# A change to a kernel

A Trainium2 kernel in raw Bass. Each change is traced through the code before it is run; then its result is given, and at the end why.

## The inputs

From the reference program:

~~~python
D_MODEL = 2048
BATCH = 1
SEQ = 256
DEPTH = 1
MIX_WIDTH = D_MODEL
ATTN_WIDTH = MIX_WIDTH // 2
REC_WIDTH = MIX_WIDTH - ATTN_WIDTH
N_ATTN_HEADS = 8
V_HEAD_DIM = ATTN_WIDTH // N_ATTN_HEADS
QK_NOPE_DIM = 128
QK_ROPE_DIM = 64
QK_HEAD_DIM = QK_NOPE_DIM + QK_ROPE_DIM
Q_LORA_RANK = 512
KV_LORA_RANK = 256
ROPE_THETA = 10000.0
Q_BLOCK = 128
N_REC_HEADS = 8
REC_HEAD_DIM = REC_WIDTH // N_REC_HEADS
CONV_WIDTH = 4
LRU_C = 8.0
N_PEER_HEADS = 8
PEER_TOPK = 16
N_KEYS = 128
N_EXPERTS = N_KEYS * N_KEYS
PEER_QUERY_DIM = 256
PEER_HALF = PEER_QUERY_DIM // 2
TOKEN_CHUNK = 128
EPS = 1e-6
OFF_CQ = 0
OFF_CKV = OFF_CQ + Q_LORA_RANK
OFF_KR = OFF_CKV + KV_LORA_RANK
OFF_XR = OFF_KR + QK_ROPE_DIM
OFF_YG = OFF_XR + REC_WIDTH
IN_COLS = OFF_YG + REC_WIDTH
DEPTH_2 = 2
CTX_LEN = 256
GRID_W = 64
POOL_WINDOWS = (2, 4, 8, 16)
POOL_W = D_MODEL // 2
POOL_GROUP = POOL_W // len(POOL_WINDOWS)
CONV_W = D_MODEL // 2
CONV_K = 3
EVEN_IN = 2 * POOL_W + 4 * CONV_W
HG_DK = 128
def setup_inputs(seed=0):
    out = dict(first_inputs(seed))
    for name, value in second_inputs(seed + 1).items():
        if name != "x":
            out[name + "_2"] = value
    return out
def setup_inputs(seed=0):
    import zlib
    import numpy as np
    out = dict(_drawn_inputs(seed))
    spreads = {}
    factors = {'b_rgate': 4.283,
     'ffn_norm_g': 6.446,
     'ctx_2': 3.838,
     'c_ctx_2': 4.805,
     'ada_b_2': 4.229,
     'post_g_2': 3.686,
     'ev_pool_scale_2': 4.089,
     'ev_conv_b_2': 25.399,
     'od_onorm_g_2': 5.823,
     'lb_logits_2': 3.789}
    for name, (base, spread) in spreads.items():
        noise = np.random.default_rng([zlib.crc32(name.encode()), seed]).standard_normal(out[name].shape)
        drawn = base * np.exp(spread * noise) if base else spread * noise
        out[name] = __import__('jax').numpy.asarray(drawn.astype(out[name].dtype))
    for name, factor in factors.items():
        out[name] = (out[name] * factor).astype(out[name].dtype)
    return out
~~~

## The kernel

This version passes the check below. Parts that the changes do not touch are left out, as marked.

~~~python
import math
from contextlib import ExitStack
import numpy as np
import concourse.bass as bass
import concourse.mybir as mybir
ALU = mybir.AluOpType
ACT = mybir.ActivationFunctionType
AX = mybir.AxisListType
F32 = mybir.dt.float32
F32R = mybir.dt.float32r
I32 = mybir.dt.int32
U32 = mybir.dt.uint32
BF16 = mybir.dt.bfloat16
P = 128
D = 2048
KT = D // P
# ... lines 17 to 19 left out
COLS = 2048
RAW, HI = 4, 2
# ... lines 22 to 32 left out
HALF = TILES // 2
WINDOWS = (2, 4, 8, 16)
GRID_W = 64
HG = 16
CH = 64
SEGMENTS = [
# ... lines 39 to 48 stand in the diff
_done = {"pool": 0, "dve": 0, "raw": 0}
for _name, _count, _kind in SEGMENTS:
    BASE[_name], KIND[_name], RANK[_name] = _n, _kind, _done[_kind]
    _n += _count
    _done[_kind] += _count
CHUNKS = _n
PV_PARTS = [("mix_g", 16), ("q_g", 4), ("kv_g", 2), ("conv_w", 32), ("conv_b", 8), ("b_rg", 8),
            ("b_ig", 8), ("lam", 8), ("attn_g", 8), ("rec_g", 8), ("ffn_g", 16), ("pre_g", 32),
            ("ada_b", 64), ("pool_scale", 8), ("conv2_w", 24), ("conv2_b", 8), ("onorm", 16),
# ... lines 58 to 64 left out
CN_PARTS = [("ident", P), ("ones", P), ("iota", P), ("iota16", 16), ("causal", P), ("inv_freq", 32),
            ("sel_lat", P), ("sel_ctx", P), ("sel2", 2)]
CN = {}
_n = 0
for _name, _count in CN_PARTS:
    CN[_name] = (_n, _n + _count)
    _n += _count
# ... lines 72 to 82 stand in the diff
_c1 = 6.28125
_c2 = float(np.float32(round((_two_pi - _c1) * 2 ** 21) / 2 ** 21))
TWO_PI = (_c1, _c2, _two_pi - _c1 - _c2)
PI_BELOW = 3.1415925
NORM_KINDS = ("ss", "ms", "sqrt", "diag", "turned", "full", "hi", "lo")
NORMS = [("n1", (2, 1, 1, 2, 16, 16, 4, 4)), ("recx", (0, 0, 0, 0, 0, 8, 2, 2)),
         ("cq", (4, 2, 1, 4, 6, 6, 3, 3)), ("ao", (2, 1, 1, 2, 8, 8, 2, 2)),
         ("n2", (2, 1, 1, 2, 16, 16, 4, 4)), ("q", (0, 0, 0, 0, 0, 16, 4, 4)),
         ("n3", (4, 1, 1, 4, 16, 16, 4, 4)), ("p0", (4, 1, 1, 0, 0, 0, 0, 0)),
         ("n4", (4, 1, 1, 4, 16, 16, 4, 4)), ("p1", (2, 1, 1, 0, 0, 0, 0, 0))]
NORM_BASE = {key: {kind: sum(c[k] for _, c in NORMS[:n]) for k, kind in enumerate(NORM_KINDS)}
             for n, (key, _) in enumerate(NORMS)}
class Own:
    def __init__(self, eng, label, sem):
        self.eng, self.label, self.sem = eng, label, sem
        self.count, self.turn, self.per, self.begin = {}, None, {}, {}
    def __call__(self, ins, tell=None):
# ... lines 100 to 102 left out
        self.eng.wait_ge(self.sem(name), n if self.turn is None else self.turn * self.per[name] + n)
# ... lines 104 to 112 left out
def build(nc, d, out):
    ctx = ExitStack()
    with ctx:
# ... lines 116 to 118 left out
        def sem(name):
            if name not in sems:
                sems[name] = ctx.enter_context(nc.semaphore(name))
            return sems[name]
# ... lines 123 to 127 left out
        raw = [sb(f"raw{i}", COLS) for i in range(RAW)]
# ... lines 129 to 139 left out
        ps = [ctx.enter_context(nc.psum_tensor(f"ps{i}", [P, 512], F32)) for i in range(8)]
        scratch = nc.dram_tensor("latent_spill", (P, TT * D), F32, kind="Internal").ap()
        def pv(name, k=0, n=None):
            a, b = PV[name]
            return params[:, a + k:(a + k + n if n else b)]
        def cn(name):
            a, b = CN[name]
            return consts[:, a:b]
# ... lines 148 to 155 left out
        RES_AT, X_AT = 0, TT * D
        res = at(RES_AT, TT * D).rearrange("p (t d) -> p t d", t=TT)
# ... lines 158 to 164 left out
        def wait_landed(eng, i, turn=None, step=0):
            v = 16 * (i // RAW + 1)
            eng.wait_ge(landed[i % RAW], v if turn is None else turn * (16 * step // RAW) + v)
# ... lines 168 to 175 left out
        def wait_product(eng, seg, c, turn=None, step=0):
            v = BASE[seg] + c + 1
            eng.wait_ge(used, v if turn is None else turn * step + v)
        def norm_wait(eng, key, kind, n):
            eng.wait_ge(sem("norm_" + kind), NORM_BASE[key][kind] + n)
# ... lines 181 to 188 left out
        def act_part(act, i, turn=None, step=0):
            if i >= LAST or kind_of(i) == "raw":
                return
            wait_landed(act, i, turn, step)
            before = i - HI
            while turn is None and before >= 0 and kind_of(before) == "raw":
                before -= HI
            if before >= 0:
                act.wait_ge(used, before + 1 if turn is None else turn * step + before + 1)
            act.activation(hi[i % HI][:, :], raw[i % RAW][:, :], ACT.Copy).then_inc(hi_by_act, 1)
# ... lines 199 to 208 left out
        def rejoin(eng, key):
            met[key] = met.get(key, 0) + 1
            eng.drain().then_inc(meet, 1)
            eng.wait_ge(meet, 3 * met[key])
        def channel_product(pe, seg, c, dst, X, n, turn=None, step=0, kt=KT, off=0, last=True, first=0):
# ... lines 214 to 242 left out
        X = operand(S)
# ... lines 244 to 260 left out
        def act_setup(act, own):
# ... lines 262 to 264 left out
            act.dma_start(gqk[:, 0:192], d["q_head_g"].broadcast_to([P, 192])).then_inc(par_in, 16)
            act.dma_start(gqk[:, 192:384], d["k_head_g"].broadcast_to([P, 192])).then_inc(par_in, 16)
            act.dma_start(res, d["x"].rearrange("(t p) d -> p t d", p=P)).then_inc(x_in, 16)
# ... lines 268 to 280 left out
        def dve_setup(dve, own):
            own(dve.memset(xr[:, :, 0:3], 0.0))
            dve.wait_ge(par_in, 80)
            lam = pv("lam")
            own(dve.tensor_scalar(relu_lam, lam, -1.0, 0.0, ALU.mult, ALU.max))
            own(dve.scalar_tensor_tensor(sp[:, 0:8], lam, -1.0, lam, ALU.mult, ALU.max), "negated_lam")
            lb = pv("lb").rearrange("p (d l h) -> p d l h", d=2, l=3)
# ... lines 288 to 312 left out
            for t in range(TT):
                own(dve.tensor_scalar(angle[:, t * 32:t * 32 + 32], cn("inv_freq"), pos[:, t:t + 1], None, ALU.mult))
            own(dve.tensor_scalar(turn_, angle, 1.0 / (2 * math.pi), ROUND, ALU.mult, ALU.add))
            own(dve.tensor_scalar(turn_, turn_, -ROUND, None, ALU.add))
            for part in TWO_PI:
                own(dve.scalar_tensor_tensor(angle, turn_, -part, angle, ALU.mult, ALU.add))
# ... lines 319 to 331 stand in the diff
                norm_wait(act, key, "full", group * (g + 1))
                ks = slice(off + g * group, off + (g + 1) * group)
                act.activation(X[0][:, ks, 0:n], X[2][:, ks, 0:n], ACT.Copy).then_inc(sem("norm_hi"), 1)
        def dve_lo(dve, key, X, n, g, group, off=0):
            norm_wait(dve, key, "hi", g + 1)
            ks = slice(off + g * group, off + (g + 1) * group)
            dve.tensor_tensor(X[1][:, ks, 0:n], X[2][:, ks, 0:n], X[0][:, ks, 0:n].bitcast(F32),
                              ALU.subtract).then_inc(sem("norm_lo"), 1)
        def dve_rms(dve, own, key, T, width=D, cols_at=0):
            c = slice(cols_at, cols_at + T)
            norm_wait(dve, key, "ss", T)
            own(dve.tensor_scalar(ss[:, c], ss[:, c], 1.0 / width, EPS, ALU.mult, ALU.add), "norm_ms")
            norm_wait(dve, key, "sqrt", 1)
            own(dve.reciprocal(rs[:, c], rs[:, c]))
        def dve_diag(dve, own, key, T, cols_at=0):
            for t in range(T):
                own(dve.tensor_scalar(diag[:, t, :], ident, rs[:, cols_at + t:cols_at + t + 1], None, ALU.mult),
                    "norm_diag")
        def dve_norm(dve, own, key, T, n, scale, bias, kts=KT, group=4, off=0, X=None, span=None):
            X = X or operand(n)
            for k in range(kts):
                norm_wait(dve, key, "turned", k + 1)
                for lo_, hi_, j in (span or ((0, n, 0),)):
                    b = bias(k, j) if bias else 0.0
                    mm = dve.tensor_scalar(X[2][:, off + k, lo_:hi_], ps[k % 8][:, lo_:hi_], scale(k, j), b,
                                           ALU.mult, ALU.add)
                mm.then_inc(sem("norm_full"), 1)
                if k % group == group - 1 and k >= group:
                    dve_lo(dve, key, X, n, k // group - 1, group, off)
            dve_lo(dve, key, X, n, kts // group - 1, group, off)
        def pe_norm(pe, key, tiles, kts=KT):
            norm_wait(pe, key, "diag", len(tiles))
            for k in range(kts):
                if k >= 8:
                    norm_wait(pe, key, "full", k - 7)
                for t, tile in enumerate(tiles):
                    mm = pe.matmul(ps[k % 8][:, t * P:(t + 1) * P], tile(k), diag[:, t, :], start=True, stop=True)
                mm.then_inc(sem("norm_turned"), 1)
        res_tiles = [lambda k, t=t: res[:, t, k * P:(k + 1) * P] for t in range(TT)]
        def pe_in(pe):
            for c in range(8):
# ... lines 373 to 375 left out
                for k in range(2):
                    for t in range(TT):
                        for j in range(2):
                            cs = slice(k * CQW + j * half, k * CQW + (j + 1) * half)
                            ts = slice(t * P, (t + 1) * P)
                            for q, (a, b) in enumerate(((X[0], w[0]), (X[1], w[0]), (X[0], wl))):
# ... lines 382 to 384 left out
            for c in range(16):
                if c >= 4:
                    pe.wait_ge(sem("xr_kept" if c - 4 < 8 else "yg_kept"), (c - 4) % 8 + 1)
                channel_product(pe, "in_ch", c, ps[4 + c % 4][:, 0:S], X, S)
# ... lines 389 to 396 left out
        def act_in(act, own):
            for c in range(16):
                act_part(act, BASE["in_tok"] + c + HI)
            for c in range(8, 16):
                act_part(act, BASE["in_ch"] + c + HI)
                wait_product(act, "in_ch", c)
                act.activation(yg[:, (c - 8) * S:(c - 7) * S], ps[4 + c % 4][:, 0:S], ACT.Gelu).then_inc(sem("yg_kept"), 1)
        rows = at(36864, 1024).rearrange("p (b n) -> p b n", b=2)
        ada_cols = cols(128)
        sc2 = silu_c.rearrange("p (s k) -> p k s", s=2)
        def ada_product(pe, g, bank):
            for c in range(4):
                w, _ = take(pe, *ADA_AT[4 * g + c])
                for k in range(4):
                    mm = pe.matmul(bank[0:2, :], sc2[:, 4 * c + k, :], w[:, k * 512:(k + 1) * 512],
                                   start=c == 0 and k == 0, stop=c == 3 and k == 3)
                mm.then_inc(used, 1)
        def ada_row(act, g, bank):
            wait_product(act, *ADA_AT[4 * g + 3])
            if g >= 2:
                act.wait_ge(sem("spread"), g - 1)
            act.activation(rows[0:2, g % 2, :], bank[0:2, :], ACT.Copy).then_inc(sem("row_kept"), 1)
        def ada_spread(pe, g, bank):
            pe.wait_ge(sem("row_kept"), g + 1)
            for j in range(4):
# ... lines 422 to 430 stand in the diff
        eight = lambda b: b.rearrange("p (h n) -> p h n", h=RH)
        def dve_rec(dve, own):
            xc = eight(xcf)
            for h in range(RH):
                own(dve.tensor_scalar(xc[:, h, :], xr[:, h, 0:S], pv("conv_w", h, 1), pv("conv_b", h, 1), ALU.mult, ALU.add))
                for j in range(1, 4):
                    own(dve.scalar_tensor_tensor(xc[:, h, :], xr[:, h, j:j + S], pv("conv_w", 8 * j + h, 1),
# ... lines 438 to 444 left out
            dve.wait_ge(sem("mult"), 1)
# ... lines 446 to 455 left out
            for h in range(RH):
                dve.scalar_tensor_tensor(X[2][:, 8 + h, :], eight(r_buf)[:, h, :], pv("rec_g", h, 1), rb,
                                         ALU.mult, ALU.mult).then_inc(sem("norm_full"), 1)
            for g in range(2):
                dve_lo(dve, "recx", X, S, g, 4, 8)
        def act_rec(act, own):
            ada_row(act, 0, ps[0])
            act_part(act, BASE["gates"])
            act.wait_ge(sem("conv"), RH)
            own(act.activation(XCo[0], eight(xcf), ACT.Copy), "xc_hi")
            ada_row(act, 1, ps[1])
            for g in range(2):
                ada_columns(act, g, ps[g])
            wait_product(act, "gates", 0)
            for h in range(RH):
                own(act.activation(eight(r_buf)[:, h, :], ps[h][:, 0:S], ACT.Sigmoid, bias=pv("b_rg", h, 1)))
# ... lines 472 to 490 left out
        def pe_rec(pe):
# ... lines 492 to 495 left out
            pe.wait_ge(sem("cols_kept"), 2)
# ... lines 497 to 505 left out
            for g, bank in ((2, 1), (3, 2), (4, 3), (5, 6)):
                pe.wait_ge(sem("gates_read"), bank + 1)
# ... lines 508 to 544 left out
        def act_attn(act, own):
# ... lines 546 to 556 left out
            for o in range(14):
# ... lines 558 to 562 left out
                act.activation(dst, ps[o % 8][:, :], ACT.Copy).then_inc(sem("qkv_kept"), 1)
# ... lines 564 to 571 left out
            for b in range(8):
                act.wait_ge(sem("turned_n"), b + 1)
                dst = QTn if b < 4 else KTn
                act.activation(dst[:, 2 * (b % 4):2 * (b % 4) + 2, :], ps[(2 * b) % 8][:, :].rearrange("p (h n) -> p h n", h=2),
                               ACT.Copy).then_inc(sem("kept_n"), 1)
            for h in range(NH):
# ... lines 578 to 586 left out
                act.activation(PT[:, b, :], ps[2 + b][:, 0:384], ACT.Copy).then_inc(sem("probs_kept"), 1)
# ... lines 588 to 593 left out
        def dve_attn(dve, own):
# ... lines 595 to 600 left out
            dve_norm(dve, own, "cq", 2, S, lambda k, j: pv("q_g", k, 1) if k < 4 else pv("kv_g", k - 4, 1), None,
                     kts=6, group=2, X=CQo)
# ... lines 603 to 629 left out
            dve.sem_inc(sem("q_ready"), 1)
# ... lines 631 to 643 left out
            def scores(h):
# ... lines 645 to 654 left out
                dve.sem_inc(sem("neg_max"), 1)
# ... lines 656 to 670 left out
        def pe_attn(pe):
# ... lines 672 to 683 left out
            for c in range(2):
                w = take(pe, "ukv", c)
                wl = w[1][:, :]
                for j in range(2):
                    for t in range(TT):
                        o = 6 + (2 * c + j) * 2 + t
                        if o == 7:
                            pe.wait_ge(sem("cols_kept"), 7)
# ... lines 692 to 704 left out
            for b in range(8):
                src = Q if b < 4 else K
                if b == 3:
                    pe.wait_ge(sem("cols_kept"), 9)
# ... lines 709 to 715 left out
                for part in range(2):
                    bank = ps[(2 * b + part) % 8]
# ... lines 718 to 728 left out
            def scores(h):
                bank = ps[h % 2]
# ... lines 731 to 738 left out
            def weighted(h):
# ... lines 740 to 749 left out
                bank = ps[4 + b]
# ... lines 751 to 753 left out
                pe.matmul(bank[:, VD:2 * VD], PT[:, b, 256:384], v(1), start=False, stop=True).then_inc(sem("attn_pv"), 1)
# ... lines 755 to 764 left out
        def pe_out(pe, seg, Xo, T, key):
            for n in range(4):
                for c in range(4):
                    if c == 0 and (n + 1) * T > 8:
                        pe.wait_ge(sem(key), (n + 1) * T - 8)
# ... lines 770 to 809 left out
        def act_query(act, own):
            for g in range(4):
# ... lines 812 to 815 left out
                act.activation(QO[0][:, ks, :], QO[2][:, ks, :], ACT.Copy).then_inc(sem("norm_hi"), 1)
            wait_product(act, "keys", 0)
            for b in range(0, 8, 2):
                act.activation(scr[:, 4 * b:4 * b + 4, :], ps[b][:, :].rearrange("p (k n) -> p k n", k=4),
                               ACT.Copy).then_inc(sem("scr_kept"), 1)
        def dve_query(dve, own):
            for c in range(KT):
                wait_product(dve, "wq", c)
# ... lines 824 to 838 left out
        def dve_top(dve, own):
# ... lines 840 to 846 left out
            for t in range(TT):
                own(dve.tensor_tensor(cand5[:, t], tk5[:, :, 0, t, :].unsqueeze(3).broadcast_to(four),
                                      tk5[:, :, 1, t, :].unsqueeze(2).broadcast_to(four), ALU.add))
# ... lines 850 to 853 left out
            own(dve.tensor_tensor(gv3, tv3, tv3[:, :, 0:1].broadcast_to([P, 16, 16]), ALU.subtract), "top_shifted")
# ... lines 855 to 859 left out
            for a in range(2):
                own(dve.tensor_tensor(eq3, cn("iota16").unsqueeze(1).broadcast_to([P, 256, 16]),
                                      pij[:, 256 * a:256 * a + 256].unsqueeze(2).broadcast_to([P, 256, 16]), ALU.is_equal))
                for t in range(TT):
                    own(dve.tensor_tensor(eq5[:, t], eq5[:, t], ix5[:, :, a, t, :].unsqueeze(2).broadcast_to(four), ALU.mult))
                own(dve.tensor_reduce(e12[:, 256 * a:256 * a + 256], eq3, AX.X, ALU.add))
            dve.wait_ge(sem("top_exp"), 1)
            own(dve.tensor_reduce(sume, gv3, AX.X, ALU.add))
            own(dve.reciprocal(sume, sume))
            own(dve.tensor_tensor(gv3, gv3, sume.unsqueeze(2).broadcast_to([P, 16, 16]), ALU.mult), "pairs_ready")
            dve.wait_ge(sem("pairs_turned"), 1)
            own(dve.tensor_copy(et[:, 0:2, :], ps[3][:, :].rearrange("p (a n) -> p a n", a=2)))
            rest = at(36096, S)
            own(dve.tensor_copy(rest, ps[6][:, 0:S]))
            for a in range(3):
                own(dve.tensor_copy(gate3[:, a, :], rest))
                if a < 2:
# ... lines 877 to 888 stand in the diff
                            pe.transpose(ps[3][:, (2 * a + t) * P:(2 * a + t + 1) * P], e12[:, (2 * a + t) * P:(2 * a + t + 1) * P], ident)
                    for t in range(TT):
                        mm = pe.transpose(ps[6][:, t * P:(t + 1) * P], gv[:, t * P:(t + 1) * P], ident)
# ... lines 892 to 943 stand in the diff
        Gf = at(12288, HALF * S)
        BATCH, HOTS = 4, 4
        BY_POOL = BATCH - 1
        hot2 = [a.bitcast(BF16).rearrange("p (t n) -> p t n", t=BATCH) for a in
                (diag_at[:, 0:256], diag_at[:, 256:512], gqk_sb[:, 0:256], at(37248, 256))]
        hot1 = at(35712, 1536).bitcast(BF16).rearrange("p (b t a n) -> p b t a n", b=HOTS, t=BATCH, a=3)
# ... lines 950 to 952 left out
        def batches(eng, part, half):
            for n in range(PEELED):
                part(n, None)
            with eng.Fori(0, (BATCHES - PEELED) // TURN) as j:
                for n in range(PEELED, PEELED + TURN):
                    part(n, j)
        def batch_wait(eng, name, half, n, j):
            v = half * BATCHES + n
            eng.wait_ge(sem(name), v if j is None else j * TURN + v)
        def dve_gates(dve, own, half):
            def part(n, j):
# ... lines 964 to 967 left out
                tokens = lambda k, m: slice(first + k, first + k + m) if j is None else bass.ds(first + k, m)
                iota1 = cn("iota")[:, half * HALF:(half + 1) * HALF].unsqueeze(1)
                shape = [P, BY_POOL, HALF]
                dve.tensor_tensor(bare[:, b], iota1.broadcast_to(shape),
                                  et[:, 0, tokens(0, BY_POOL)].unsqueeze(2).broadcast_to(shape), ALU.is_equal).then_inc(sem("bare"), 1)
                shape = [P, BATCH, KEYS]
                dve.tensor_tensor(hot2[b], cn("iota").unsqueeze(1).broadcast_to(shape),
                                  et[:, 1, tokens(0, BATCH)].unsqueeze(2).broadcast_to(shape), ALU.is_equal)
                last = tokens(BY_POOL, 1)
                dve.scalar_tensor_tensor(hot1[:, b, BY_POOL], iota1.broadcast_to([P, 3, HALF]), et[:, 0, last],
                                         gate3[:, :, last].broadcast_to([P, 3, HALF]),
# ... lines 979 to 1002 left out
        def act_gates(act, own, half):
            def part(n, j):
                batch_wait(act, "dense_mm", half, n + 1, j)
                to = slice(n * BATCH, (n + 1) * BATCH) if j is None else bass.ds(j * (TURN * BATCH) + n * BATCH, BATCH)
                act.activation(G[:, :, to].rearrange("p i t -> p t i"),
                               ps[n % 8][:, 0:BATCH * HALF].rearrange("p (t i) -> p t i", t=BATCH),
                               ACT.Copy).then_inc(sem("dense_kept"), 1)
# ... lines 1010 to 1070 left out
        def act_v(act, own, half):
            base = BASE[f"v{half}"]
            def w_hi(j, py, r, c):
                act.activation(wpart[:, r % 2, 0, :], v_source(j, py, c), ACT.Copy).then_inc(sem("w_hi"), 1)
            w_hi(None, 0, 0, 0)
            w_hi(None, 0, 1, 1)
            def turn(j, py):
                for r in range(RAW):
                    c = r if py is None else RAW * py + r
                    act.wait_ge(used, value(j, py, RAW, base + r + 1))
                    act_part(act, base + c + HI, j, RAW if py is None else 0)
# ... lines 1082 to 1084 left out
        def dve_v(dve, own, half):
            base = BASE[f"v{half}"]
# ... lines 1087 to 1092 left out
            def turn(j, py):
                for r in range(RAW):
                    c = r if py is None else RAW * py + r
                    dve_part(dve, base + c + HI, j, RAW if py is None else 0)
# ... lines 1097 to 1100 left out
            for t in range(TT):
                for n in range(4):
                    r = res[:, t, n * 512:(n + 1) * 512]
                    dve.tensor_tensor(r, r, ps[4 * t + n][:, :], ALU.add).then_inc(sem("experts_kept"), 1)
        N2 = 2 * S
        X2 = operand(N2)
        ctx_res = at(20480, TT * D).rearrange("p (t d) -> p t d", t=TT)
        both_tiles = [lambda k, t=t: (res if t < 2 else ctx_res)[:, t % 2, k * P:(k + 1) * P] for t in range(4)]
        a4 = ada_cols.rearrange("p (l k s) -> p l k s", l=2, s=2)
        SPAN = ((0, S, 0), (S, N2, 1))
        mix = at(20480, KT * N2).rearrange("p (k n) -> p k n", k=KT)
        pooled_hi = at_r(0, 8 * N2).rearrange("p (k n) -> p k n", k=8)
        pooled_lo = at_r(20480, 8 * N2).rearrange("p (k n) -> p k n", k=8)
        vs = at(34816, 1024).rearrange("p (b n) -> p b n", b=2)
        PADW = 4 * 80 + S + 16
        pads = at(35840, 2 * PADW).rearrange("p (b n) -> p b n", b=2)
        rcount = at(37024, N2)
        def act_n3(act, own):
# ... lines 1119 to 1128 stand in the diff
            dve_norm(dve, own, "n3", 4, N2, *modulated(0), span=SPAN)
        def pe_even(pe):
            for c in range(8):
                channel_product(pe, "ev_a", c, ps[c][:, :], X2, N2)
            w = take(pe, "pool", 0)
            wl = w[1][:, :]
            pe.wait_ge(sem("a_kept"), 8)
            for g in range(4):
                pe.wait_ge(sem("pool_lo"), 2 * g + 2)
                for o in range(2):
                    for k in range(2):
                        cs = slice((g * 2 + k) * 256 + o * P, (g * 2 + k) * 256 + (o + 1) * P)
# ... lines 1141 to 1144 left out
            for c in range(40):
# ... lines 1146 to 1151 left out
                channel_product(pe, "ev_b", c, ps[c % 8][:, :], X2, N2)
        def act_even(act, own):
            for c in range(8):
# ... lines 1155 to 1158 left out
                act_part(act, BASE["ev_a"] + c + HI)
                wait_product(act, "ev_a", c)
                if c >= 2:
                    act.wait_ge(sem("pool_full"), c - 1)
                act.activation(vs[:, c % 2, :], ps[c][:, :], ACT.Copy).then_inc(sem("a_kept"), 1)
# ... lines 1164 to 1166 left out
            act_part(act, BASE["pool"] + HI)
            for c in range(8):
                act_part(act, BASE["ev_b"] + c + HI)
                wait_product(act, "ev_b", c)
# ... lines 1171 to 1173 left out
            for j in range(8):
                for q in range(4):
                    c = 8 + 4 * j + q
                    act_part(act, BASE["ev_b"] + c + HI)
                    wait_product(act, "ev_b", c)
                    if q == 0:
                        if j >= 1:
                            act.wait_ge(sem("u_made"), j)
                        act.activation(bx, ps[c % 8][:, :], ACT.Copy).then_inc(sem("bx_kept"), 1)
# ... lines 1183 to 1186 left out
        def pooled_hi_part(act, c):
            act.wait_ge(sem("pool_full"), c + 1)
            act.activation(pooled_hi[:, c, :], mix[:, c, :], ACT.Copy).then_inc(sem("pool_hi"), 1)
        bx, bg, conv = at(0, N2), at(N2, N2), at(2 * N2, N2)
        up = at(3 * N2, 2 * (S + 2)).rearrange("p (s n) -> p s n", s=2)
        def dve_even(dve, own):
            dve.wait_ge(sem("tables_in"), 16)
            for c in range(8):
# ... lines 1195 to 1218 left out
                src, dst, width, step = b0, b1, PADW, 1
# ... lines 1220 to 1242 left out
            for j in range(8):
                bank = lambda q: ps[(8 + 4 * j + q) % 8][:, :]
                dve.wait_ge(sem("bx_kept"), j + 1)
                wait_product(dve, "ev_b", 8 + 4 * j + 1)
                own(dve.tensor_tensor(up[:, :, 1:S + 1], two(bank(1)), two(bx), ALU.mult), "u_made")
                own(dve.tensor_scalar(two(conv), up[:, :, 0:S], pv("conv2_w", j, 1), pv("conv2_b", j, 1), ALU.mult, ALU.add))
                for t in range(1, 3):
                    own(dve.scalar_tensor_tensor(two(conv), up[:, :, t:t + S], pv("conv2_w", 8 * t + j, 1), two(conv), ALU.mult, ALU.add))
                wait_product(dve, "ev_b", 8 + 4 * j + 2)
                own(dve.tensor_tensor(conv, conv, bank(2), ALU.mult))
# ... lines 1253 to 1263 left out
        Y = at(20480, 4 * D).rearrange("p (t d) -> p t d", t=4)
        post = at(4096, D)
        ctx2 = at(6144, TT * D).rearrange("p (t d) -> p t d", t=TT)
        def act_mix(act, own):
            for g in range(4):
                act.activation(X2[0][:, 4 * g:4 * g + 4, :], mix[:, 4 * g:4 * g + 4, :], ACT.Copy).then_inc(sem("mix_hi"), 1)
            act_stream(act, "ev_out")
        def dve_mix(dve, own):
# ... lines 1272 to 1275 left out
            for n in range(4):
                wait_product(dve, "ev_out", 4 * n + 3)
                for t in range(4):
                    dve.tensor_copy(Y[:, t, n * 512:(n + 1) * 512], ps[(4 * n + t) % 8][:, :]).then_inc(sem("y0_kept"), 1)
        def pe_mix(pe):
            pe.wait_ge(sem("mix_lo"), 4)
            pe_out(pe, "ev_out", X2, 4, "y0_kept")
        def act_post(act, own, key, layer, T):
            act.dma_start(post_at(layer), d["post_g"][layer:layer + 1, :].broadcast_to([P, D])).then_inc(sem(key + "_in"), 16)
            act.dma_start(at(0, TT * D), scratch).then_inc(sem(key + "_in"), 16)
            if layer == 0:
                act.dma_start(ctx2, d["ctx"].rearrange("(t p) d -> p t d", p=P)).then_inc(sem(key + "_in"), 16)
            for t in range(T):
# ... lines 1289 to 1294 stand in the diff
            dve.wait_ge(sem(key + "_in"), 48 if layer == 0 else 32)
            for k in ((0, 1) if layer == 0 else (2,)):
                own(dve.tensor_tensor(gates_bc[:, k, :], gates_bc[:, k, :], post_at(layer), ALU.mult))
            dve_rms(dve, own, key, T)
            for t in range(T):
                g = gates_bc[:, (t // 2) if layer == 0 else 2, :]
                own(dve.scalar_tensor_tensor(Y[:, t, :], Y[:, t, :], rs[:, t:t + 1], g, ALU.mult, ALU.mult))
                x_ = res[:, t, :] if t < 2 else ctx2[:, t - 2, :]
                dst = res[:, t, :] if t < 2 else Y[:, t, :]
                own(dve.tensor_tensor(dst, x_, Y[:, t, :], ALU.add), key + "_done")
        ctx3 = at(24576, TT * D).rearrange("p (t d) -> p t d", t=TT)
        l1_tiles = [lambda k, t=t: (res if t < 2 else ctx3)[:, t % 2, k * P:(k + 1) * P] for t in range(4)]
        def act_n4(act, own):
            act.dma_start(scratch, at(0, TT * D)).then_inc(sem("spilled"), 16)
# ... lines 1309 to 1314 stand in the diff
        V = at(20480, 4 * D).rearrange("p (t d) -> p t d", t=4)
        def dve_values(dve, own):
            for n in range(4):
                wait_product(dve, "od_v", 4 * n + 3)
                for t in range(4):
                    dve.tensor_copy(V[:, t, n * 512:(n + 1) * 512], ps[(4 * n + t) % 8][:, :]).then_inc(sem("v_kept"), 1)
# ... lines 1321 to 1332 left out
        decay = [cols(8) for _ in range(2)]
        blast = [cols(8) for _ in range(2)]
        oml_c = omlb
        NC2 = N2 // CH
# ... lines 1337 to 1378 left out
        def pe_sum(pe, h):
            pe.wait_ge(sem("o_squared"), h + 1)
            pe.matmul(ps[7][:, S:N2], ones, osq, start=True, stop=True).then_inc(sem("o_summed"), 1)
# ... lines 1382 to 1405 left out
        def act_dir(act, h, z):
            A, B, C, KI = dir_bufs(z)
            zb = ps[z][:, :]
            wait_product(act, "od_heads", 4 * h + z)
# ... lines 1410 to 1420 left out
        def act_heads(act, own):
            first = BASE["od_heads"]
            for h in range(HG + 1):
# ... lines 1424 to 1431 left out
                if h < HG:
                    act_part(act, first + 4 * h + 3 + HI)
                    wait_product(act, "od_heads", 4 * h + 3)
                    act.activation(qbuf, ps[2][:, 0:S], ACT.Copy).then_inc(sem("qg_kept"), 1)
                    if h >= 1:
                        act.wait_ge(sem("head_done"), h)
                    act.activation(gbuf, ps[2][:, S:N2], ACT.Silu).then_inc(sem("qg_kept"), 1)
# ... lines 1439 to 1504 left out
        def act_fin(act, own):
            X_ = operand(S)
            for g in range(4):
                act.activation(X_[0][:, 4 * g:4 * g + 4, :], OT[:, 4 * g:4 * g + 4, :], ACT.Copy).then_inc(sem("fin_hi"), 1)
            act_stream(act, "od_out")
        def dve_fin(dve, own):
# ... lines 1511 to 1515 left out
            for n in range(4):
                wait_product(dve, "od_out", 4 * n + 3)
                for t in range(TT):
                    dve.tensor_copy(Y[:, t, n * 512:(n + 1) * 512], ps[2 * n + t][:, :]).then_inc(sem("y1_kept"), 1)
        def pe_fin(pe):
            pe.wait_ge(sem("fin_lo"), 4)
            pe_out(pe, "od_out", operand(S), TT, "y1_kept")
        nothing = lambda *a: None
        STAGES = [
            (nothing, act_setup, dve_setup),
            (lambda pe: pe_norm(pe, "n1", res_tiles),
             lambda a, o: (a.wait_ge(x_in, 16), act_norm(a, o, "n1", [res[:, t, :] for t in range(TT)], S)),
             lambda v, o: (dve_rms(v, o, "n1", TT), dve_diag(v, o, "n1", TT),
                           dve_norm(v, o, "n1", TT, S, lambda k, j: pv("mix_g", k, 1), None))),
# ... lines 1530 to 1532 left out
            (lambda pe: pe_out(pe, "out", X, TT, "out1_kept"), lambda a, o: act_stream(a, "out"), dve_out1),
        ]
        if STOP >= 2:
            STAGES += [
                (lambda pe: pe_norm(pe, "n2", res_tiles),
                 lambda a, o: act_norm(a, o, "n2", [res[:, t, :] for t in range(TT)], S),
                 lambda v, o: (dve_rms(v, o, "n2", TT), dve_diag(v, o, "n2", TT),
                               dve_norm(v, o, "n2", TT, S, lambda k, j: pv("ffn_g", k, 1), None))),
                (pe_query, act_query, dve_query),
                (pe_ada, act_top, lambda v, o: (dve_top(v, o), dve_ada(v, o))),
            ]
            for half_ in range(2 if STOP > 2 else 0):
                STAGES += [
                    (lambda e, h=half_: pe_gates(e, h), lambda e, o, h=half_: act_gates(e, o, h), lambda e, o, h=half_: dve_gates(e, o, h)),
                    (lambda e, h=half_: pe_u(e, h), lambda e, o, h=half_: act_u(e, o, h), lambda e, o, h=half_: dve_u(e, o, h)),
                    (lambda e, h=half_: pe_v(e, h), lambda e, o, h=half_: act_v(e, o, h), lambda e, o, h=half_: dve_v(e, o, h)),
# ... lines 1549 to 1558 stand in the diff
                (lambda pe: pe_norm(pe, "n4", l1_tiles), act_n4, dve_n4),
                (lambda pe: pe_out(pe, "od_v", X2, 4, "v_kept"), lambda a, o: (act_masks(a), act_stream(a, "od_v")), dve_values),
                (pe_heads, act_heads, dve_heads),
                (pe_fin, act_fin, dve_fin),
                (nothing, lambda a, o: act_post(a, o, "p1", 1, 2), lambda v, o: dve_post(v, o, "p1", 1, 2)),
            ]
        def act_store(act, own):
            act.dma_start(out.rearrange("(t p) d -> p t d", p=P), res).then_inc(sem("stored"), 16)
            act.wait_ge(sem("stored"), 16)
        STAGES.append((nothing, act_store, nothing))
        block = ctx.enter_context(nc.Block())
        @block.sync
        def _(sp):
            for i in range(RAW):
                sp.dma_start(raw[i][:, :], d["stream"][i]).then_inc(landed[i], 16)
            turns = LAST // RAW
            with sp.Fori(1, turns) as j:
                for r in range(RAW):
                    sp.wait_ge(used, j * RAW + (r + 1 - RAW))
                    sp.dma_start(raw[r][:, :], d["stream"][j * RAW + r]).then_inc(landed[r], 16)
            for i in range(turns * RAW, LAST):
                sp.wait_ge(used, i + 1 - RAW)
                sp.dma_start(raw[i % RAW][:, :], d["stream"][i]).then_inc(landed[i % RAW], 16)
        @block.gpsimd
        def _(pool):
            def part(i, turn=None, step=0):
                v = rank_of(i) + 1
                pool.wait_ge(hi_by_act, v if turn is None else turn * step + v)
                pool.tensor_tensor(lo[i % RAW][:, :], raw[i % RAW][:, :], hi[i % HI][:, :].bitcast(F32),
                                   ALU.subtract).then_inc(split["pool"], 1)
            def split_run(run):
                first = BASE[run[0]]
                end = min(BASE[run[-1]] + COUNT[run[-1]], LAST)
                turns = max(end - first, 0) // RAW
                if turns > 0:
                    with pool.Fori(0, turns) as j:
                        for r in range(RAW):
                            part(first + r, j, RAW)
                for i in range(first + turns * RAW, end):
                    part(i)
            for run in RUNS[:-1]:
                split_run(run)
            for half in range(2 if STOP > 2 else 0):
                pool_gates(pool, half)
            split_run(RUNS[-1])
        @block.tensor
        def _(pe):
            for stage in STAGES:
                stage[0](pe)
                rejoin(pe, "pe")
        @block.scalar
        def _(act):
            own = Own(act, "act_own", sem)
            for stage in STAGES:
# ... lines 1613 to 1615 left out
        def _(dve):
# ... lines 1617 to 1632 left out
def layout(i):
# ... lines 1634 to 1639 left out
    parts = {
        "in_tok": padded(tok), "in_ch": channel_chunks(w_in[:, CQW:]), "gates": gates,
        "uq": token_chunks(i["w_uq"][0]), "ukv": ukv, "out": token_chunks(i["w_out"][0]),
        "wq": channel_chunks(i["peer_w_q"][0]), "keys": keys,
        "ev_a": ev_in_chunks(i["ev_w_in_2"][0])[:8], "ev_b": ev_in_chunks(i["ev_w_in_2"][0])[8:],
        "pool": i["ev_pool_w_2"][0].reshape(4, 2, P, 256).transpose(2, 0, 1, 3).reshape(1, P, COLS),
        "ev_out": token_chunks(i["ev_w_out_2"][0]),
# ... lines 1647 to 1652 left out
    for name, count, _ in SEGMENTS:
# ... lines 1654 to 1657 left out
    for half in range(2):
        rows = slice(half * HALF * P, (half + 1) * HALF * P)
# ... lines 1660 to 1662 left out
    for name, count, _ in SEGMENTS:
# ... lines 1664 to 1699 left out
def tables():
# ... lines 1701 to 1708 left out
    rows = np.broadcast_to(np.concatenate(parts)[None], (P, 5 * 2 * S))
# ... lines 1710 to 1725 left out
~~~

## The check

Each version is built for the chip and then run in the instruction-level simulator with its race detector on. The run must end, and the outputs must be finite and agree with the reference within bounds. A version can fail by a data race, a semaphore race, a deadlock, NaN or inf, wrong values, a read of memory that it has not written, or a refusal by the build. The simulator fills memory that was never written with NaN and refuses most reads of bytes that still belong to an earlier tile.

## Change 1, to the kernel above

~~~diff
--- before.py
+++ after.py
@@ -39,10 +39,11 @@
     ("in_tok", 8, "pool"), ("in_ch", 16, "pool"), ("ada_conv", 8, "raw"), ("gates", 1, "pool"),
     ("ada_lru", 16, "raw"), ("ada_cq", 4, "raw"), ("uq", 3, "pool"), ("ukv", 2, "pool"),
     ("ada_rope", 8, "raw"), ("out", 16, "pool"), ("wq", 16, "pool"), ("keys", 1, "pool"),
-    ("ada_top", 60, "raw"),
+    ("ada_top", 36, "raw"),
     ("u0", HALF, "dve"), ("v0", HALF, "dve"), ("u1", HALF, "dve"), ("v1", HALF, "dve"),
+    ("ada_n3", 8, "raw"),
     ("ev_a", 8, "pool"), ("pool", 1, "pool"), ("ev_b", 40, "pool"), ("ev_out", 16, "pool"),
-    ("od_v", 16, "pool"), ("od_heads", 64, "pool"), ("od_out", 16, "pool"),
+    ("ada_post", 16, "raw"), ("od_v", 16, "pool"), ("od_heads", 64, "pool"), ("od_out", 16, "pool"),
 ]
 BASE, KIND, RANK = {}, {}, {}
 _n = 0
@@ -72,11 +73,11 @@
 CNN = _n
 COUNT = {name: count for name, count, _ in SEGMENTS}
 RUNS = [["in_tok", "in_ch"], ["gates"], ["uq", "ukv"], ["out", "wq", "keys"],
-        ["ev_a", "pool", "ev_b", "ev_out", "od_v", "od_heads", "od_out"]]
-ADA = [(layer, n) for layer in range(2) for n in range(8)] + [(layer, n) for layer in range(2) for n in range(8, 12)]
-ADA_COLS = 16
+        ["ev_a", "pool", "ev_b", "ev_out"], ["od_v", "od_heads", "od_out"]]
+_columns = [(layer, n) for layer in range(2) for n in range(8)]
+ADA = _columns[:14] + [(0, n) for n in range(8, 12)] + _columns[14:] + [(1, n) for n in range(8, 12)]
 ADA_AT = [(name, c) for name, count, _ in SEGMENTS if name.startswith("ada_") for c in range(count)]
-STREAM_END = {1: BASE["wq"], 2: BASE["u0"], 3: BASE["ev_a"], 4: BASE["od_v"]}
+STREAM_END = {1: BASE["wq"], 2: BASE["u0"], 3: BASE["ada_n3"], 4: BASE["od_v"]}
 LRU_C = 8.0
 ROUND = 1.5 * 2.0 ** 23
 _two_pi = 2 * math.pi
@@ -319,13 +320,15 @@
             own(dve.tensor_scalar(angle, angle, PI_BELOW, -PI_BELOW, ALU.min, ALU.max))
             own(dve.scalar_tensor_tensor(turn_, angle, -1.0, angle, ALU.mult, ALU.max))
             own(dve.tensor_scalar(turn_, turn_, -1.0, math.pi / 2, ALU.mult, ALU.add), "angles")
-        def act_norm(act, own, key, tiles, n, width=D, cols_at=0, kts=KT, group=4, off=0, X=None):
+        def act_norm(act, own, key, tiles, n, width=D, cols_at=0, kts=KT, group=4, off=0, X=None, between=None):
             X = X or operand(n)
             for t, tile in enumerate(tiles):
                 own(act.activation(junk[:, 0:width], tile, ACT.Square, accum_out=ss[:, cols_at + t:cols_at + t + 1]),
                     "norm_ss")
             norm_wait(act, key, "ms", 1)
             own(act.activation(rs[:, cols_at:cols_at + len(tiles)], ss[:, cols_at:cols_at + len(tiles)], ACT.Sqrt), "norm_sqrt")
+            if between:
+                between(act)
             act_hi(act, key, X, n, kts, group, off)
         def act_hi(act, key, X, n, kts, group, off=0):
             for g in range(kts // group):
@@ -422,9 +425,12 @@
                 mm = pe.matmul(bank[:, 2 * j:2 * j + 2], rows[0:2, g % 2, j * P:(j + 1) * P], cn("sel2")[0:2, :],
                                start=True, stop=True)
             mm.then_inc(sem("spread"), 1)
+        def columns_kept(eng, g):
+            eng.wait_ge(sem("cols_kept"), sum(n < 8 for _, n in ADA[:g]))
         def ada_columns(act, g, bank):
+            layer, n = ADA[g]
             act.wait_ge(sem("spread"), g + 1)
-            act.activation(ada_cols[:, 8 * g:8 * g + 8], bank[:, 0:8], ACT.Copy).then_inc(sem("cols_kept"), 1)
+            act.activation(ada_cols[:, 64 * layer + 8 * n:64 * layer + 8 * n + 8], bank[:, 0:8], ACT.Copy).then_inc(sem("cols_kept"), 1)
         XCo = operand(S, RH, X_AT)
         r_buf, i_buf = at(8192, RH * S), at(10240, RH * S)
         xcf, t1, t2 = at(18080, RH * S), at(20128, RH * S), at(22176, RH * S)
@@ -877,12 +883,14 @@
                     own(dve.tensor_tensor(rest, rest, gate3[:, a, :], ALU.subtract))
         gates_bc = at(28672, 3 * D).rearrange("p (g n) -> p g n", g=3)
         GATE = {(0, 0): 0, (0, 1): 1, (1, 0): 2}
-        FIRST_TOP = ADA_AT.index(("ada_top", 0)) // 4
+        group_of = lambda name: ADA_AT.index((name, 0)) // 4
+        FIRST_TOP, FIRST_GATE, FIRST_N3, FIRST_POST = group_of("ada_top"), ADA.index((0, 8)), group_of("ada_n3"), group_of("ada_post")
         ada_bank = lambda g: ps[g % 2]
+        gate_banks = lambda g: (ps[4], ps[5]) if g % 2 == 0 else (ps[2], ps[7])
         def pe_ada(pe):
             pe.wait_ge(sem("scr_kept"), 8)
-            for g in range(FIRST_TOP, len(ADA)):
-                if g == ADA_COLS:
+            for g in range(FIRST_TOP, FIRST_N3):
+                if g == FIRST_GATE + 3:
                     pe.wait_ge(sem("pairs_ready"), 1)
                     for a in range(2):
                         for t in range(TT):
@@ -892,52 +900,52 @@
                     mm.then_inc(sem("pairs_turned"), 1)
                 if g >= FIRST_TOP + 2:
                     pe.wait_ge(sem("row_kept"), g - 1)
-                    pe.wait_ge(sem("cols_kept"), min(g - 1, ADA_COLS))
+                    columns_kept(pe, g - 1)
                 ada_product(pe, g, ada_bank(g))
                 if g > FIRST_TOP:
                     spread(pe, g - 1)
-            spread(pe, len(ADA) - 1)
+            spread(pe, FIRST_N3 - 1)
         def spread(pe, g):
-            if g < ADA_COLS:
+            if g < FIRST_GATE:
                 return ada_spread(pe, g, ada_bank(g))
             pe.wait_ge(sem("row_kept"), g + 1)
-            if g > ADA_COLS:
-                pe.wait_ge(sem("gate_kept"), g - ADA_COLS)
+            if g >= FIRST_GATE + 2:
+                pe.wait_ge(sem("gate_kept"), g - FIRST_GATE - 1)
             row = rows[0:2, g % 2, :]
-            pe.matmul(ps[4][:, :], cn("sel_lat")[0:2, :], row, start=True, stop=True)
-            pe.matmul(ps[5][:, :], cn("sel_ctx")[0:2, :], row, start=True, stop=True).then_inc(sem("spread"), 1)
+            lat, ctx_ = gate_banks(g)
+            pe.matmul(lat[:, :], cn("sel_lat")[0:2, :], row, start=True, stop=True)
+            pe.matmul(ctx_[:, :], cn("sel_ctx")[0:2, :], row, start=True, stop=True).then_inc(sem("spread"), 1)
         def act_top(act, own):
             gate_in = sem("gates_in")
             for k, (layer, _) in enumerate(((0, 0), (0, 1), (1, 0))):
                 act.dma_start(gates_bc[:, k, :], d["ada_b_gate"][layer:layer + 1, :].broadcast_to([P, D])).then_inc(gate_in, 16)
-            for g in range(FIRST_TOP, len(ADA)):
+            for g in range(FIRST_TOP, FIRST_N3):
                 ada_row(act, g, ada_bank(g))
-                if FIRST_TOP < g <= ADA_COLS:
+                if FIRST_TOP < g <= FIRST_GATE:
                     ada_columns(act, g - 1, ada_bank(g - 1))
-                if g == ADA_COLS - 1:
+                if g == FIRST_GATE + 1:
                     act.wait_ge(sem("top_shifted"), 1)
                     own(act.activation(gv, gv, ACT.Exp), "top_exp")
             for i in range(BASE["u0"], BASE["u0"] + HI):
                 act_part(act, i)
+        def gate_kept(dve, own, g, gs):
+            dve.wait_ge(sem("spread"), g + 1)
+            for k, bank in ((0, gate_banks(g)[0]), (1, gate_banks(g)[1])):
+                gate = gates_bc[:, k, gs]
+                own(dve.tensor_tensor(gate, gate, bank[:, :], ALU.add), "gate_kept" if k else None)
+        def final_columns(dve, own, layer):
+            a3 = ada_cols[:, 64 * layer:64 * layer + 64].rearrange("p (k s) -> p k s", s=2)
+            bias = pv("ada_b")[:, 32 * layer:32 * layer + 32]
+            own(dve.tensor_tensor(a3, a3, bias.unsqueeze(2).broadcast_to([P, 32, 2]), ALU.add))
+            own(dve.tensor_scalar(a3[:, 16:32, :], a3[:, 16:32, :], 1.0, None, ALU.add))
+            own(dve.tensor_tensor(a3[:, 16:32, :], a3[:, 16:32, :],
+                                  pv("pre_g")[:, 16 * layer:16 * layer + 16].unsqueeze(2).broadcast_to([P, 16, 2]), ALU.mult))
         def dve_ada(dve, own):
             dve.wait_ge(sem("gates_in"), 48)
-            for layer in range(2):
-                for n in range(8, 12):
-                    dve.wait_ge(sem("spread"), ADA.index((layer, n)) + 1)
-                    gs = slice((n - 8) * 512, (n - 7) * 512)
-                    g0 = gates_bc[:, GATE[layer, 0], gs]
-                    own(dve.tensor_tensor(g0, g0, ps[4][:, :], ALU.add))
-                    if layer == 0:
-                        g1 = gates_bc[:, 1, gs]
-                        own(dve.tensor_tensor(g1, g1, ps[5][:, :], ALU.add))
-                    dve.sem_inc(sem("gate_kept"), 1)
-            dve.wait_ge(sem("cols_kept"), ADA_COLS)
-            a4 = ada_cols.rearrange("p (l k s) -> p l k s", l=2, s=2)
-            bias = pv("ada_b").rearrange("p (l k) -> p l k", l=2)
-            own(dve.tensor_tensor(a4, a4, bias.unsqueeze(3).broadcast_to([P, 2, 32, 2]), ALU.add))
-            own(dve.tensor_scalar(a4[:, :, 16:32, :], a4[:, :, 16:32, :], 1.0, None, ALU.add))
-            own(dve.tensor_tensor(a4[:, :, 16:32, :], a4[:, :, 16:32, :],
-                                  pv("pre_g").rearrange("p (l k) -> p l k", l=2).unsqueeze(3).broadcast_to([P, 2, 16, 2]), ALU.mult))
+            for n in range(4):
+                gate_kept(dve, own, FIRST_GATE + n, slice(n * 512, (n + 1) * 512))
+            columns_kept(dve, FIRST_GATE)
+            final_columns(dve, own, 0)
             for i in range(HI):
                 dve_part(dve, BASE["u0"] + i)
         G = at(12288, HALF * S).rearrange("p (i t) -> p i t", i=HALF)
@@ -1119,10 +1127,24 @@
             act.dma_start(ctx_res, d["ctx"].rearrange("(t p) d -> p t d", p=P)).then_inc(sem("ctx_in"), 16)
             act.dma_start(scratch, at(0, TT * D)).then_inc(sem("spilled"), 16)
             act.wait_ge(sem("ctx_in"), 16)
-            act_norm(act, own, "n3", [(res if t < 2 else ctx_res)[:, t % 2, :] for t in range(4)], N2)
+            def between(act):
+                for g in range(FIRST_N3, FIRST_POST):
+                    ada_row(act, g, ps[6 + g % 2])
+                for g in range(FIRST_N3, FIRST_POST):
+                    ada_columns(act, g, ps[6 + g % 2])
+                for i in range(HI):
+                    act_part(act, BASE["ev_a"] + i)
+            act_norm(act, own, "n3", [(res if t < 2 else ctx_res)[:, t % 2, :] for t in range(4)], N2, between=between)
             act.wait_ge(sem("spilled"), 16)
         def modulated(layer):
             return (lambda k, j: a4[:, layer, 16 + k, j:j + 1]), (lambda k, j: a4[:, layer, k, j:j + 1])
+        def pe_n3(pe):
+            for g in range(FIRST_N3, FIRST_POST):
+                ada_product(pe, g, ps[6 + g % 2])
+            for g in range(FIRST_N3, FIRST_POST):
+                ada_spread(pe, g, ps[6 + g % 2])
+            columns_kept(pe, FIRST_POST)
+            pe_norm(pe, "n3", both_tiles)
         def dve_n3(dve, own):
             dve_rms(dve, own, "n3", 4)
             dve_diag(dve, own, "n3", 4)
@@ -1289,6 +1311,21 @@
                 own(act.activation(junk, Y[:, t, :], ACT.Square, accum_out=ss[:, t:t + 1]), "norm_ss")
             norm_wait(act, key, "ms", 1)
             own(act.activation(rs[:, 0:T], ss[:, 0:T], ACT.Sqrt), "norm_sqrt")
+            if layer == 0:
+                for g in range(FIRST_POST, len(ADA)):
+                    ada_row(act, g, ps[g - FIRST_POST])
+                for i in range(HI):
+                    act_part(act, BASE["od_v"] + i)
+        def pe_post(pe):
+            for g in range(FIRST_POST, len(ADA)):
+                ada_product(pe, g, ps[g - FIRST_POST])
+                if g > FIRST_POST:
+                    spread_gate(pe, g - 1)
+            spread_gate(pe, len(ADA) - 1)
+        def spread_gate(pe, g):
+            pe.wait_ge(sem("row_kept"), g + 1)
+            pe.matmul(ps[4 + g - FIRST_POST][:, :], cn("sel_lat")[0:2, :], rows[0:2, g % 2, :],
+                      start=True, stop=True).then_inc(sem("spread"), 1)
         def post_at(layer):
             return at(4096, D) if layer == 0 else at(24576, D)
         def dve_post(dve, own, key, layer, T):
@@ -1309,6 +1346,12 @@
             act_norm(act, own, "n4", [(res if t < 2 else ctx3)[:, t % 2, :] for t in range(4)], N2)
             act.wait_ge(sem("spilled"), 32)
         def dve_n4(dve, own):
+            dve.wait_ge(sem("spread"), len(ADA))
+            for n in range(4):
+                gate = gates_bc[:, 2, n * 512:(n + 1) * 512]
+                own(dve.tensor_tensor(gate, gate, ps[4 + n][:, :], ALU.add))
+            columns_kept(dve, len(ADA))
+            final_columns(dve, own, 1)
             dve_rms(dve, own, "n4", 4)
             dve_diag(dve, own, "n4", 4)
             dve_norm(dve, own, "n4", 4, N2, *modulated(1), span=SPAN)
@@ -1549,10 +1592,10 @@
                 ]
         if STOP >= 4:
             STAGES += [
-                (lambda pe: pe_norm(pe, "n3", both_tiles), act_n3, dve_n3),
+                (pe_n3, act_n3, dve_n3),
                 (pe_even, act_even, dve_even),
                 (pe_mix, act_mix, dve_mix),
-                (nothing, lambda a, o: act_post(a, o, "p0", 0, 4), lambda v, o: dve_post(v, o, "p0", 0, 4)),
+                (pe_post, lambda a, o: act_post(a, o, "p0", 0, 4), lambda v, o: dve_post(v, o, "p0", 0, 4)),
             ]
         if STOP >= 5:
             STAGES += [
~~~

### Trace

**Step 1. The diff in order.**
- SEGMENTS: `ada_top` 60 to 36; new raw `ada_n3` 8 before `ev_a`; new raw `ada_post` 16 before `od_v`.
- RUNS: the last run is cut into `["ev_a", "pool", "ev_b", "ev_out"]` and `["od_v", "od_heads", "od_out"]`. ADA is reordered, `ADA_COLS` goes, `STREAM_END[3]` moves.
- `act_norm`: hook `between` after the Sqrt, before `act_hi`.
- `columns_kept`, and `ada_columns` writing by (layer, n): `ada_cols`, semaphore `cols_kept`.
- `pe_ada`, `spread`, `act_top`, `dve_ada`: groups up to `FIRST_N3`; gate banks alternate (4,5) and (2,7); `gate_kept` becomes an `own` increment.
- `act_n3`, `pe_n3`: two groups in ps[6], ps[7].
- `act_post`, `pe_post`: four groups in ps[0..3], spread into ps[4..7].
- `dve_n4`: gate 2 and the layer 1 columns. STAGES uses `pe_n3` and `pe_post`.

**Step 2. Group numbers.** The raw chunks before the top are 8 + 16 + 4 + 8 = 36, or nine groups, so `FIRST_TOP` = 9. With 36 more, `FIRST_N3` = 18; `FIRST_POST` = 20; 16 more chunks give 24 = len(ADA). ADA[14..17] = (0, 8..11), so `FIRST_GATE` = 14. ADA[18], ADA[19] are (1,6), (1,7); ADA[20..23] are (1, 8..11). The stream stays 96 raw chunks. `columns_kept` gives 14 for g = 14 to 18 and 16 for g = 20. The numbers agree.

**Step 3. Does the top stage still move?** At g = 17 PE waits `pairs_ready`. That needs `top_exp`, which ACT issues at g = 15 after row 15. Row 15 needs `spread` 14, meaning groups 0 to 13; PE spreads group 13 after product 14. DVE then waits `pairs_turned`, given by PE before product 17. `spread(16)` comes after product 17 and waits `gate_kept` 1, which DVE gives after `dve_top`, on group 14's spread. `spread(17)` waits `gate_kept` 2, for group 15. Group 16 reuses banks 4 and 5 after group 14 was read; 17 reuses 2 and 7 after 15. The pair transposes use ps[3] and ps[6], outside all gate banks. No cycle here.

**Step 4. The removed `sem_inc`.** The old `dve.sem_inc(sem("gate_kept"), 1)` becomes `"gate_kept" if k else None`, on the second bank's add. A DVE queue is strict FIFO and the increment is attached to the engine instruction, so the ps[4] read, issued earlier, is covered. The body of `Own.__call__` is left out, but `own(...)` without a name is used elsewhere.

**Step 5. `rows` in its new places.** `rows` is 36864 to 37888. `pads` is 35840 to 37024 and `rcount` is 37024 to 37536, both used in the even stage. `rejoin` closes n3 before and the mix stage before `pe_post`. Their use does not meet that of `rows`. In post, Y is 20480 to 28672, `gates_bc` to 34816, ctx2 to 10240: disjoint. Where `silu_c` lives is left out.

**Step 6. n3 banks.** PE writes ps[6], ps[7]; ACT reads them for row and columns; `columns_kept(pe, 20)` waits for 16 before `pe_norm` writes any bank. `ada_spread` writes the bank after `row_kept`. Row 19 waits `spread` 18, groups 0 to 17, so rows of parity 1 are free. The last ACT read of ps[6] and ps[7] precedes the norm. Closed by the wait of `columns_kept`.

**Step 7. Post banks.** Rows 20 to 23 sit in ps[0..3], each waiting `spread` g-1. PE does product 21, then spread 20, and so on: row 22 needs `spread` 21, which PE gives after product 21. It moves. ps[4..7] are read in `dve_n4` behind `wait_ge(sem("spread"), 24)`, before `dve_diag`; `pe_norm` writes banks only after norm_diag. Ordered.

**Step 8. Hi halves by ACT.** The v1 tail's `act_part(base + c + HI)` now hits `ada_n3`, kind raw, and returns. The `between` hook does `BASE["ev_a"] + 0, 1`; `act_even` continues from c + HI. The ev_out tail meets `ada_post`, and `act_post` supplies od_v 0 and 1. Each chunk gets one hi.

**Step 9. The lo halves: who runs the new run, and when?** The Pool block is untouched:
`for run in RUNS[:-1]: split_run(run)`
`for half in range(2 if STOP > 2 else 0): pool_gates(pool, half)`
`split_run(RUNS[-1])`.
Before the change RUNS had five entries. RUNS[:-1] ended at `["out", "wq", "keys"]`, then came the gates, then the whole ev and od run. Now RUNS has six entries, so RUNS[:-1] holds `["ev_a", "pool", "ev_b", "ev_out"]`, and only the od run remains behind `pool_gates`. Pool's program order thus puts 8 + 1 + 40 + 16 = 65 chunks of `ev_*` ahead of both gates halves.

**Step 10. Can Pool pass that run early?** The first trip is `part(BASE["ev_a"])`, which does `pool.wait_ge(hi_by_act, v)` with v = rank + 1. The pool chunks before it number 8+16+1+3+2+16+16+1 = 63. `act_part` increments `hi_by_act` for dve chunks too (only raw returns), so a rank that fits the passing code counts the 4·HALF u and v chunks as well. HALF is 64, because `iota` has 128 columns and is cut in two halves. So v = 63 + 256 + 1 = 320. The body of `rank_of` is left out; a rank counting only pool chunks would, in the passing version, let ev_a's subtraction start before its hi existed. Before the gates ACT has made 63 + HI = 65 increments. The rest come from the u and v stages and, for ev_a, from `between` in n3.

**Step 11. Do the gates need Pool?** `BY_POOL = BATCH - 1`: DVE builds `bare` for three tokens of a batch and increments `bare`; its full gated `hot1[:, b, BY_POOL]` is only for the last token. The other three of `hot1` are Pool's part in `pool_gates`. The `pe_gates` waits are left out, but its product needs all four, and ACT waits `dense_mm` from it. Without Pool, PE does not reach `dense_mm`, ACT stays in `act_gates`, and `rejoin` keeps PE, ACT and DVE out of the u0 stage. Pool waits for hi 320, which ACT can give only after the gates, both halves and v1. That is a cycle: Pool on ACT, ACT on PE, PE on Pool. Nothing in SP breaks it, as the stream waits on `used`.

**Step 12. Weighing.** The arithmetic of the groups, banks and `rows` holds. The split of RUNS meets a slice that still means "all but one". The stall is met on every schedule, at the first gates stage, before any new n3 or post code. The forecast is a deadlock.

Verdict before the run: it deadlocks (chance of passing: 3 in 100).

### Result

The version deadlocked.

~~~text
DeadlockException: Deadlock detected!
simulate(): machine quiescent with 50 timeline(s) still parked — deadlock:
  core 0 I-15583: parked on SemWait { wait: SyncWait { sync_type: semaphore, id: 145, ant_name: Some("dense_mm"), wait_mode: sem_ge_imm, wait_value: Some(1), wait_reg: None }, receive_overhead_ns: 8 }
  core 0 I-18698: parked on SemWait { wait: SyncWait { sync_type: semaphore, id: 145, ant_name: Some("dense_mm"), wait_mode: sem_ge_imm, wait_value: Some(1), wait_reg: None }, receive_overhead_ns: 7 }
[cut]
~~~

## Trying a fix

Steps 9 to 11 found this fault. Two of the 50 parked timelines wait for `dense_mm` at 1, the first gates product, which lacks Pool's part; the rest of the message is cut. Pool must run both `ev` and `od` runs after `pool_gates`.

~~~diff
--- before.py
+++ after.py
@@ -1640,9 +1640,10 @@
                 for i in range(first + turns * RAW, end):
                     part(i)
-            for run in RUNS[:-1]:
+            for run in RUNS[:-2]:
                 split_run(run)
             for half in range(2 if STOP > 2 else 0):
                 pool_gates(pool, half)
-            split_run(RUNS[-1])
+            for run in RUNS[-2:]:
+                split_run(run)
         @block.tensor
         def _(pe):
~~~

Pool now reaches `pool_gates` after `keys`, as in the passing version, then splits 65 `ev` chunks and 96 `od` chunks in stream order, skipping the raw `ada_post`. No buffer or count is added. The remaining risk is what the deadlock hid: the place of `silu_c`, and the left-out `take`, `act_stream` and `dve_part` meeting raw chunks. The printed group, bank and row orders hold, so a pass is likelier than not. Chance of passing: 77 in 100.

The patched version passed the check.

The patched version passed, so the moved slice was the fault, and no second fault showed behind it in the simulator; it was not run on a chip. The patch cures the cycle and keeps the whole change: in the printed code `RUNS[-2:]` gives up no overlap that the passing kernel had. The left-out places that the forecast named gave no trouble in this run.

## Why change 1 failed

Each engine works its program in order, so a wait may stand ahead of a phase only if its increment can come without that phase. The rule comes from the code: the first `ev_a` split waits for an increment that ACT makes in `between` of `act_n3`, which lies behind the gates, and the gates need Pool. Before the change `RUNS[:-1]` ended with `["out", "wq", "keys"]`, and that kept all `ev_*` and `od_*` chunks behind `pool_gates`. The same cycle of waits would hang a chip (not run).

The trace in hindsight. The forecast was right. Steps 9 to 11 decided it, and they hold: the slice, the `hi_by_act` wait, and the need for Pool in the gates. Recounted: groups 9, 14, 18, 20 and 24; 8+16+1+3+2+16+16+1 = 63; 8+1+40+16 = 65 `ev_*` chunks; 320 under the stated reading of `rank_of`. Step 10 rests on the left-out `rank_of`, and step 11 on the left-out bodies of `pool_gates` and `pe_gates`; the message bears out the stall but not the exact 320. Step 4 left `Own.__call__` open and step 5 the place of `silu_c`. The pass of the patched version, whose patch leaves the column, bank and gate code alone, agrees with the orders read for that code, in the simulator only; it does not settle each reason given for them.

To carry over. When a list of work runs is split or extended, check every slice such as `RUNS[:-1]` and `RUNS[-1]` that places another phase between its entries, and trace whether the first wait of a moved run can be met before that phase.
